# A change to a kernel

A Trainium2 kernel in raw Bass. Each change is traced through the code before it is run; then its result is given, and at the end why.

## The inputs

From the reference program:

~~~python
D_MODEL = 1024
BATCH = 1
SEQ = 1024
DEPTH = 1
DEC_BATCH = 1
DEC_SEQ = 512
PAST_LEN = 128
N_META = 16
GRID_W = 64
HEAD_DIM = 64
NA_HEADS = 8
NA_WIDTH = NA_HEADS * HEAD_DIM
NA_MAX_KH = 8
NA_KW = 16
DIFF_HEADS = 4
DIFF_WIDTH = DIFF_HEADS * 2 * HEAD_DIM
MIX_WIDTH = NA_WIDTH + DIFF_WIDTH
PROJ_WIDTH = 3 * NA_WIDTH + 3 * DIFF_WIDTH
Q_BLOCK = 128
ROPE_THETA = 10000.0
N_EXPERTS = 16
EC_CAPACITY_FACTOR = 2
D_FF_EXPERT = 2048
RMS_EPS = 1e-6
SUBLN_EPS = 1e-5
kernel_name = 'hymba_na_diffattn_ec_encoder'
_drawn_inputs = setup_inputs
def setup_inputs(seed: int = 0) -> dict:
    key = jax.random.key(seed)
    ks = jax.random.split(key, 20)
    f32 = jnp.float32
    nrm = lambda k, shape, s: jax.random.normal(k, shape, f32) * s
    return {
        'x_prompt': nrm(ks[0], (BATCH, SEQ, D_MODEL), 1.0),
        'x_sample': nrm(ks[1], (DEC_BATCH, DEC_SEQ, D_MODEL), 1.0),
        'meta_tokens': nrm(ks[2], (N_META, D_MODEL), 1.0),
        'norm_mix': 1.0 + nrm(ks[3], (DEPTH, D_MODEL), 0.01),
        'w_in': nrm(ks[4], (DEPTH, D_MODEL, PROJ_WIDTH), D_MODEL ** -0.5),
        'na_rpb': nrm(ks[5], (DEPTH, NA_HEADS, 2 * NA_MAX_KH - 1, 2 * NA_KW - 1), 0.02),
        'na_meta_bias': nrm(ks[6], (DEPTH, NA_HEADS, N_META), 0.02),
        'lambda_q1': nrm(ks[7], (DEPTH, HEAD_DIM), 0.1),
        'lambda_k1': nrm(ks[8], (DEPTH, HEAD_DIM), 0.1),
        'lambda_q2': nrm(ks[9], (DEPTH, HEAD_DIM), 0.1),
        'lambda_k2': nrm(ks[10], (DEPTH, HEAD_DIM), 0.1),
        'diff_subln': 1.0 + nrm(ks[11], (DEPTH, 2 * HEAD_DIM), 0.01),
        'w_out': nrm(ks[12], (DEPTH, MIX_WIDTH, D_MODEL), MIX_WIDTH ** -0.5),
        'norm_ffn': 1.0 + nrm(ks[13], (DEPTH, D_MODEL), 0.01),
        'w_router': nrm(ks[14], (DEPTH, D_MODEL, N_EXPERTS), D_MODEL ** -0.5),
        'w_gate': nrm(ks[15], (DEPTH, N_EXPERTS, D_MODEL, D_FF_EXPERT), D_MODEL ** -0.5),
        'w_up': nrm(ks[16], (DEPTH, N_EXPERTS, D_MODEL, D_FF_EXPERT), D_MODEL ** -0.5),
        'w_down': nrm(ks[17], (DEPTH, N_EXPERTS, D_FF_EXPERT, D_MODEL), D_FF_EXPERT ** -0.5),
        'final_norm': 1.0 + nrm(ks[18], (D_MODEL,), 0.01),
    }
def setup_inputs(seed=0):
    import zlib
    import numpy as np
    out = dict(_drawn_inputs(seed))
    spreads = {}
    factors = {'norm_mix': 4.65,
     'na_rpb': 8.0,
     'na_meta_bias': 8.0,
     'lambda_k1': 14.103,
     'lambda_q2': 5.126,
     'lambda_k2': 8.0,
     'diff_subln': 6.807,
     'norm_ffn': 4.663,
     'final_norm': 33.461,
     'lambda_q1': 4.076}
    for name, (base, spread) in spreads.items():
        noise = np.random.default_rng([zlib.crc32(name.encode()), seed]).standard_normal(out[name].shape)
        drawn = base * np.exp(spread * noise) if base else spread * noise
        out[name] = __import__('jax').numpy.asarray(drawn.astype(out[name].dtype))
    for name, factor in factors.items():
        out[name] = (out[name] * factor).astype(out[name].dtype)
    return out
~~~

## The kernel

This version passes the check below. Parts that the changes do not touch are left out, as marked.

~~~python
from contextlib import ExitStack
import numpy as np
import concourse.bass as bass
from concourse import mybir
f32 = mybir.dt.float32
f32r = mybir.dt.float32r
u32 = mybir.dt.uint32
ALU = mybir.AluOpType
ACT = mybir.ActivationFunctionType
AX = mybir.AxisListType
P = 128
D = 1024
KD = D // P
N_META = 16
# ... lines 15 to 19 left out
FULL = N_REAL // P
TAIL = 2 * N_META
# ... lines 22 to 33 left out
KH, KW = 8, 16
MASKED = -1e30
RMS_EPS, SUB_EPS = 1e-6, 1e-5
LAMBDA_INIT = 0.2
QCH = NTOK // 4
FCH = 256
# ... lines 40 to 45 left out
CREDIT = 1
# ... lines 47 to 79 left out
def build(nc, x_all, w_in, w_out, w_router, w_gate, w_up, w_down, rpb, meta_bias, lambdas, vecs,
# ... lines 81 to 85 left out
    COFF = 2 * KW - 1
# ... lines 87 to 89 left out
    with ctx:
# ... lines 91 to 105 left out
        R = Region(start)
# ... lines 107 to 114 left out
        ms = R("ms", [P, 2, 1])
        ms2 = R("ms2", [P, 2, 1])
# ... lines 117 to 131 left out
        R = Region(const_end)
# ... lines 133 to 154 left out
        R = Region(kind_off)
# ... lines 156 to 159 left out
        R = Region(kind_off)
        q_swp = R("q_swp", [P, NTOK])
        k_swp = R("k_swp", [P, NTOK])
        R = Region(kind_off)
# ... lines 164 to 167 left out
        R = Region(const_end)
# ... lines 169 to 173 left out
        R = Region(after_w)
# ... lines 175 to 181 left out
        R = Region(after_h)
# ... lines 183 to 194 left out
        R = Region(const_end)
# ... lines 196 to 198 left out
        xg = R("xg", [HS, 2, D])
# ... lines 200 to 207 left out
        ye = R("ye", [HS, 2, D])
        R = Region(const_end)
        g_fin = R("g_fin", [P, D])
        xf = R("xf", [P, FULL, D])
        yo = R("yo", [P, 2, D])
        junk3 = R("junk3", [P, 2, D])
        ps = ctx.enter_context(nc.psum_tensor("ps", [P, 8 * 512], f32))
        BANK = 512
# ... lines 216 to 222 left out
        ss_ready, ms_ready, rstd_ready = sem("ss_ready"), sem("ms_ready"), sem("rstd_ready")
        xn_ready, xT_ready, h_ready = sem("xn_ready"), sem("xT_ready"), sem("h_ready")
        h_scaled, h_hi_done = sem("h_scaled"), sem("h_hi_done")
        w_qkv_in, pj_ready = sem("w_qkv_in"), sem("pj_ready")
        wq_hi_done, wq_lo_done = sem("wq_hi_done"), sem("wq_lo_done")
        pj_evac, vt_ready, v_evac = sem("pj_evac"), sem("vt_ready"), sem("v_evac")
# ... lines 229 to 231 left out
        na_s, na_sb, na_e, na_t = sem("na_s"), sem("na_sb"), sem("na_e"), sem("na_t")
        na_et_a, na_et_d, na_o, na_mix = sem("na_et_a"), sem("na_et_d"), sem("na_o"), sem("na_mix")
# ... lines 234 to 236 left out
        df_t, df_et_a, df_et_d = sem("df_t"), sem("df_et_a"), sem("df_et_d")
        df_o, df_mix, df_sq = sem("df_o"), sem("df_mix"), sem("df_sq")
# ... lines 239 to 245 left out
        xn2_out = [sem(f"xn2_out{b}") for b in range(2)]
        ss2_ready, ms2_ready, rstd2_ready = sem("ss2_ready"), sem("ms2_ready"), sem("rstd2_ready")
        xn2_ready, h2_ready, h2_evac = sem("xn2_ready"), sem("h2_ready"), sem("h2_evac")
# ... lines 249 to 255 left out
        gu_ready, part_done, sum_done, silu_done = sem("gu_ready"), sem("part_done"), sem("sum_done"), sem("silu_done")
# ... lines 257 to 262 left out
        ss3, ms3, rstd3, y3 = sem("ss3"), sem("ms3"), sem("rstd3"), sem("y3")
        y_out = [sem(f"y_out{b}") for b in range(2)]
# ... lines 265 to 274 left out
        def apart(eng):
            eng.sem_inc(passed[eng.engine], 1)
# ... lines 277 to 281 left out
        PAIRS = FULL // 2
        w_in_v = w_in.rearrange("(k p) n -> p k n", p=P)
        w_out_v = w_out.rearrange("(k p) n -> p k n", p=P)
        def bcast(handle, off, dims):
            row = int(np.prod(handle.shape[1:]))
            return bass.AP(tensor=handle, offset=off, ap=[[row, handle.shape[0]]] + dims)
# ... lines 288 to 294 stand in the diff
            sp.dma_start(lam4[:, :, :], lambdas.partition_broadcast(P)).then_inc(const_in, 16)
            sp.dma_start(cos[:, :], rope[0]).then_inc(const_in, 16)
            sp.dma_start(sin[:, :], rope[1]).then_inc(const_in, 16)
            def load_w(kind, u, uu):
                sp.wait_ge(wq_lo_done, KD * uu + CREDIT)
# ... lines 300 to 303 left out
            with sp.Fori(0, PAIRS) as i:
                for b in range(2):
                    sp.wait_ge(xn_ready, 2 * i + CREDIT)
                    sp.dma_start(xt[:, b, :], x_all[bass.ds((2 * i + b) * P, P), :]).then_inc(x_in[b], 16)
            sp.wait_ge(xn_ready, 2 * PAIRS + CREDIT)
            sp.dma_start(xt[0:TAIL, 0, :], x_all[N_REAL:NTOK, :]).then_inc(x_in[0], 16)
# ... lines 310 to 321 left out
            for c, n, ws in runs:
                first_off = ws - c + KW - 1
                src = bass.AP(tensor=rpb.tensor, offset=first_off, ap=[[COFF, hr], [1, KW]])
                dst = bass.AP(tensor=bias_h, offset=c * row + ws, ap=[[GRID_W, hr], [1, KW]])
                if n > 1:
                    src = bass.AP(tensor=rpb.tensor, offset=first_off, ap=[[0, n], [COFF, hr], [1, KW]])
                    dst = bass.AP(tensor=bias_h, offset=c * row + ws, ap=[[row + 1, n], [GRID_W, hr], [1, KW]])
                sp.dma_start(dst, src).then_inc(diag_in, 16)
            sp.wait_ge(diag_in, 16 * len(runs))
            def load_bias(u):
                for a in range(2):
                    h = bass.ds(2 * u + a, 1)
                    lo, up = bias_d[:, h, :, :], bias_d[:, h, :, :]
                    for dst, src in (
# ... lines 336 to 340 left out
                    ):
                        sp.dma_start(dst, src.rearrange("c h t k -> c (h t) k")).then_inc(bias_in, 16)
                    sp.dma_start(bias_i[:, a, 512:528],
                                 meta_bias[h, :].rearrange("a m -> (a m)").partition_broadcast(P)).then_inc(bias_in, 16)
            def store_mix(col):
                cols = bass.ds(col, P)
                sp.dma_start(mix_d[0:N_REAL, cols].rearrange("(t p) f -> p t f", p=P), mix[:, 0:FULL, :]).then_inc(mix_out, 16)
                sp.dma_start(mix_d[N_REAL:NTOK, cols], mix[0:TAIL, FULL, :]).then_inc(mix_out, 16)
            sp.wait_ge(mask_ready, 1)
            load_bias(0)
            with sp.Fori(0, UNITS - 1) as u:
                load_w(0, u + 1, u + 1)
                sp.wait_ge(na_sb, NS * (u + 1) + CREDIT)
                load_bias(u + 1)
                sp.wait_ge(na_mix, NS * (u + 1) + CREDIT)
                store_mix(u * P)
            load_w(1, 0, UNITS)
            sp.wait_ge(na_mix, NS * UNITS + CREDIT)
            store_mix((UNITS - 1) * P)
            def df_unit(u, last):
                if not last:
                    load_w(1, u + 1, u + 1 + UNITS)
                for n, (src, dst) in enumerate(((qT, q_swp), (kT, k_swp))):
                    sp.wait_ge(pj_evac, NCH * u + NCH * UNITS + 4 * n + 4)
                    for g in range(4):
                        o = g ^ 1
                        sp.dma_start(dst[32 * g:32 * g + 32, :], src[32 * o:32 * o + 32, :]).then_inc(swp_in[n], 16)
                if last:
                    sp.wait_ge(pj_ready, NCH * 2 * UNITS + CREDIT)
                    sp.dma_start(w_out_sb[:, :, :], w_out_v).then_inc(w_out_in, 16)
                    sp.dma_start(w_rt[:, :, :], w_router).then_inc(w_out_in, 16)
                sp.wait_ge(df_mix, DS * u + DS + CREDIT)
# ... lines 373 to 376 left out
            def c_loads(T, b, rows):
                if not isinstance(T, int) or T >= 2:
                    sp.wait_ge(mT_ready, T - 1)
                sp.dma_start(mixs[0:rows, b, :], mix_d[bass.ds(T * P, rows), :]).then_inc(mixs_in[b], 16)
                if not isinstance(T, int) or T >= 2:
                    sp.wait_ge(x2_ready, T - 1)
                sp.dma_start(xr[0:rows, b, :], x_all[bass.ds(T * P, rows), :]).then_inc(xr_in[b], 16)
            def c_stores(t, b, rows):
# ... lines 385 to 387 left out
                sp.dma_start(h_d[bass.ds(t * P, rows), :], xn2[0:rows, b, :]).then_inc(xn2_out[b], 16)
# ... lines 389 to 392 left out
            with sp.Fori(0, PAIRS - 1) as i:
# ... lines 394 to 396 left out
            c_loads(FULL, 0, TAIL)
            c_stores(FULL - 2, 0, P)
            c_stores(FULL - 1, 1, P)
            c_stores(FULL, 0, TAIL)
            sp.wait_ge(lg_ready, NT)
            with sp.Fori(0, N_EXP) as e:
                one = bass.ds(e, 1)
                for n in range(PIECES):
                    sp.wait_ge(lo_done, PIECES * e + n + 1)
                    if n < GU:
                        c = n // 2
                        src = (w_gate, w_up)[n % 2][one, :, c * FCH:(c + 1) * FCH].rearrange("o (k p) f -> p (o k) f", p=P)
                        dst = raw[:, n % NRAW, :].rearrange("p (k f) -> p k f", f=FCH)
                    else:
                        c = n - GU
                        src = w_down[one, :, c * P:(c + 1) * P].rearrange("o (m p) n -> p (o m) n", p=P)
                        dst = raw[:, n % NRAW, :].rearrange("p (m n) -> p m n", n=P)
                    sp.dma_start(dst, src).then_inc(raw_in[n % NRAW], 16)
            sp.wait_ge(added, N_EXP + 1)
            sp.dma_start(g_fin[:, :], final_norm.partition_broadcast(P)).then_inc(g_in, 16)
            for n in range(PAIRS):
                sp.dma_start(xf[:, 2 * n:2 * n + 2, :],
# ... lines 419 to 425 stand in the diff
        @block.scalar
        def _(act):
            own = Chain(act_own)
            def copy(out, in_, scale=1.0):
                return act.activation(out, in_, ACT.Copy, scale=scale)
            for started in (df_sq, affT_evac):
                act.sem_inc(started, CREDIT)
            act.wait_ge(lam_dot, 2)
            act.activation(lam_e[:, :], lam_s[:, :], ACT.Exp).then_inc(lam_exp, 1)
# ... lines 435 to 441 stand in the diff
                    a_tile(b, 16 * i + 16, P)
            def h_parts(i, bs, rows):
                for b in bs:
                    act.wait_ge(h_scaled, 2 * i + b + 1 + CREDIT)
                    copy(hT_hi[:, :, bass.ds((2 * i + b) * P, rows)], h_full[:, b, :, 0:rows]).then_inc(h_hi_done, 1)
            def split_wq(uu, k):
                if k == 0:
                    act.wait_ge(w_qkv_in, 48 * (uu + 1))
                    act.wait_ge(pj_ready, NCH * uu + CREDIT)
                copy(wq_hi[:, k, :], wqkv[:, k, :]).then_inc(wq_hi_done, 1)
            a_squares(0)
            with act.Fori(1, PAIRS) as i:
                a_squares(i)
                h_parts(i - 1, (0, 1), P)
            act.wait_ge(rstd_ready, 2 * PAIRS + CREDIT)
            a_tile(0, 16 * PAIRS + 16, TAIL)
            h_parts(PAIRS - 1, (0, 1), P)
            for k in range(KD):
                split_wq(0, k)
            h_parts(PAIRS, (0,), TAIL)
            def evac(uu):
                for n, (which, c) in enumerate(CHUNKS):
                    if (which, c) == (2, 0):
                        act.wait_ge(mix_out, 32 * uu + CREDIT)
                    act.wait_ge(pj_ready, NCH * uu + n + 1 + CREDIT)
                    src = ps[:, (6 + n % 2) * BANK:(6 + n % 2) * BANK + QCH]
                    dst = (qT, kT, vT)[which]
                    copy(dst[:, c * QCH:(c + 1) * QCH], src, DH ** -0.5 if which == 0 else 1.0).then_inc(pj_evac, 1)
            act.wait_ge(fill_in, 16 * (GRID_W * NA_HEADS * ROFF * GRID_W // (P * 960)))
            with act.Fori(0, UNITS) as u:
                evac(u)
                for s in range(NS + 2):
# ... lines 474 to 483 left out
                    if s < NS:
                        a, t, rows, k0, ninth, _ = NA[s]
                        act.wait_ge(na_sb, u * NS + s + 1 + CREDIT)
                        if s >= 2:
                            act.wait_ge(na_t, u * NS + s - 1)
                        if s >= 4:
                            act.wait_ge(na_mix, u * NS + s - 3 + CREDIT)
                        cols = slice(512, 528) if k0 is None else slice(0, 592 if ninth is not None else 528)
                        act.activation(e_na[0:rows, s % 2, cols], s2[0:rows, s % 2, cols], ACT.Exp,
                                       bias=nmax[0:rows, s % 2, 0:1], scale=-1.0,
                                       accum_out=ssum[0:rows, s % 4, 0:1]).then_inc(na_e, 1)
# ... lines 495 to 498 left out
            def df_unit(u, last):
                act.wait_ge(df_sq, DS * u + CREDIT)
                evac(u + UNITS)
                for s in range(DS + 3):
# ... lines 503 to 515 left out
                    if s < DS:
# ... lines 517 to 520 left out
                        for c in range(2):
                            act.wait_ge(df_m, 2 * (u * DS + s) + c + 1)
                            act.activation(e_df[0:rows, s % 2, c, 0:w], e_df[0:rows, s % 2, c, 0:w],
                                           ACT.Exp, bias=nmax[0:rows, s % 2, c:c + 1], scale=-1.0,
                                           accum_out=ssum[0:rows, s % 4, c:c + 1]).then_inc(df_e, 1)
                    if 0 <= s - 3 < DS:
                        n = s - 3
                        t, rows, keep, k0, kt = DF[n]
                        act.wait_ge(df_mix, u * DS + n + 1 + CREDIT)
                        act.wait_ge(df_sq, u * DS + max(n - 1, 0) + CREDIT)
                        apart(act)
                        act.activation(e_sq[0:keep, n % 2, :], mix[0:keep, t, :], ACT.Square,
                                       accum_out=ms_d[0:keep, t, bass.ds(u, 1)]).then_inc(df_sq, 1)
# ... lines 534 to 537 left out
            def mix_hi(T, b, rows):
                act.wait_ge(mT_ready, T + 1)
                if not isinstance(T, int) or T >= 2:
                    act.wait_ge(o_ready, T - 1)
                for h in range(2):
                    k0 = h * KD // 2
                    src = ps[:, h * BANK:(h + 1) * BANK].rearrange("p (k r) -> p k r", r=P)
                    copy(mixT_hi[:, b, k0:k0 + KD // 2, 0:rows], src[:, :, 0:rows],
                         vec[:, 2 * KD + k0:2 * KD + k0 + 1]).then_inc(mixT_hi_done, 1)
            def softmax_rows(t, b, rows):
                act.wait_ge(lg_max, t + 1)
                act.activation(lg_e[0:rows, b, :], ps[0:rows, 6 * BANK:6 * BANK + N_EXP], ACT.Exp,
                               bias=nmax[0:rows, b, 0:1], accum_out=ssum[0:rows, b, 0:1]).then_inc(lg_exp, 1)
# ... lines 551 to 576 stand in the diff
            c_slot(FULL - 2, 0, TAIL)
            c_slot(FULL - 1, 1, 0)
            c_slot(FULL, 0, 0)
            def split_hi(e, n):
# ... lines 581 to 600 left out
            def expert(e, last):
                for m in range(NF):
                    i = NF * e + m
                    act.wait_ge(gu_ready, i + 1)
                    act.wait_ge(sum_done, i + CREDIT)
                    src = ps[:, 2 * (m % 2) * BANK:2 * (m % 2 + 1) * BANK].rearrange("p (j n) -> p j n", j=2)
                    copy(part[:, m % 2, :, :], src[:, :, SLOTS:2 * SLOTS]).then_inc(part_done, 1)
# ... lines 608 to 611 left out
                    act.wait_ge(sum_done, i + 2 + CREDIT)
# ... lines 613 to 628 left out
            act.sem_inc(ye_a, 1)
# ... lines 630 to 632 left out
            with act.Fori(0, N_EXP - 1) as e:
                expert(e, False)
            expert(N_EXP - 1, True)
            for n in range(PAIRS):
# ... lines 637 to 647 stand in the diff
            dve.memset(mask_fill[:, :], MASKED).then_inc(fill_ready, 1)
            dve.wait_ge(const_in, 16 * 5)
            for n in range(2):
                dve.tensor_tensor_reduce(out=lam_t[:, n, :], in0=lam4[:, 2 * n, :], in1=lam4[:, 2 * n + 1, :],
                                         scale=1.0, scalar=0.0, op0=ALU.mult, op1=ALU.add,
                                         accum_out=lam_s[:, n:n + 1]).then_inc(lam_dot, 1)
            dve.wait_ge(lam_exp, 1)
            own.mark(dve.tensor_tensor(neglam[:, :], lam_e[:, 1:2], lam_e[:, 0:1], ALU.subtract))
            own.settle(dve)
            own.mark(dve.tensor_scalar(neglam[:, :], neglam[:, :], -LAMBDA_INIT, None, ALU.add))
# ... lines 658 to 666 stand in the diff
                                      ALU.mult).then_inc(xn_ready, 1)
            def a_scale(i, bs, rows):
                for b in bs:
                    dve.wait_ge(xT_ready, 2 * i + b + 1 + CREDIT)
                    src = ps[:, 2 * b * BANK:(2 * b + 2) * BANK].rearrange("p (k r) -> p k r", r=P)
                    dve.tensor_tensor(h_full[:, b, :, 0:rows], src[:, :, 0:rows],
                                      bcast(vec, 0, [[1, KD], [0, rows]]), ALU.mult).then_inc(h_scaled, 1)
            def h_parts(i, bs, rows):
                for b in bs:
# ... lines 676 to 679 left out
            def split_wq(uu, k):
                dve.wait_ge(wq_hi_done, KD * uu + k + 1)
                dve.tensor_tensor(wq_lo[:, k, :], wqkv[:, k, :], wq_hi[:, k, :].bitcast(f32),
                                  ALU.subtract).then_inc(wq_lo_done, 1)
            a_norm(0, (0, 1), P)
            a_scale(0, (0, 1), P)
            with dve.Fori(1, PAIRS) as i:
# ... lines 687 to 690 left out
            a_norm(PAIRS, (0,), TAIL)
            h_parts(PAIRS - 1, (0, 1), P)
# ... lines 693 to 695 left out
            a_scale(PAIRS, (0,), TAIL)
            h_parts(PAIRS, (0,), TAIL)
# ... lines 698 to 701 left out
            def evac_v(uu):
                for g in range(4):
                    dve.wait_ge(vt_ready, 4 * uu + g + 1)
                    src = ps[:, (4 + g % 2) * BANK:(5 + g % 2) * BANK].rearrange("p (j n) -> p j n", n=P)
                    if g < 3:
                        dve.tensor_copy(v[:, 4 * g:4 * g + 4, :], src).then_inc(v_evac, 1)
                    else:
                        dve.tensor_copy(v[0:TAIL, 4 * g, :], src[0:TAIL, 0, :]).then_inc(v_evac, 1)
            def na_mix_part(u, n):
# ... lines 711 to 718 left out
                dve.tensor_scalar(mix[0:rows, t, a * DH:(a + 1) * DH], ps[0:rows, off:off + DH],
                                  rec[0:rows, n % 4, 0:1], None, ALU.mult).then_inc(na_mix, 1)
            per = NS + sum(1 for x in NA if x[3] is not None)
            with dve.Fori(0, UNITS) as u:
                own.enter(u, per)
                dve.wait_ge(bias_in, 16 * 12 * (u + 1))
                for s in range(NS + 3):
# ... lines 726 to 737 left out
                    if s < NS:
# ... lines 739 to 743 left out
                        def add_bias(c, w, bias, init, acc):
                            return dve.tensor_tensor_reduce(
                                out=s2[0:rows, s % 2, c:c + w], in0=ps[0:rows, c0 + c:c0 + c + w], in1=bias,
                                scale=-1.0, scalar=init, op0=ALU.add, op1=ALU.min, accum_out=acc)
                        m = nmax[0:rows, s % 2, 0:1]
                        apart(dve)
                        if k0 is None:
                            add_bias(512, 16, bias_i[0:rows, a, 512:528], 3e38, m).then_inc(na_sb, 1)
                        elif ninth is not None:
                            own.mark(dve.memset(mx0[:, s % 2, :], 3e38))
                            add_bias(0, 592, bias_i[:, a, :], 3e38, m).then_inc(na_sb, 1)
                        else:
                            own.mark(add_bias(512, 16, bias_i[:, a, 512:528], 3e38, mx0[:, s % 2, :]))
                            own.settle(dve)
                            apart(dve)
                            add_bias(0, 512, bias_e[:, a, r0 - 1:r0 + 7, :].rearrange("p t k -> p (t k)"),
                                     mx0[:, s % 2, :], m).then_inc(na_sb, 1)
# ... lines 761 to 770 left out
            def df_unit(u, turn, last):
# ... lines 772 to 779 left out
                for t0, nt, rows in ((0, FULL, P), (FULL, 1, TAIL)):
                    src = ps[0:rows, 0:2 * BANK].rearrange("p (c n) -> p c n", c=2)
                    own.mark(dve.tensor_scalar(nsm[0:rows, :, t0 * N_META:(t0 + nt) * N_META],
                                               src[:, :, t0 * N_META:(t0 + nt) * N_META], -1.0, None, ALU.mult))
                own.settle(dve)
                dve.sem_inc(df_msn, 1)
                for t0, nt, rows in ((0, FULL, P), (FULL, 1, TAIL)):
# ... lines 787 to 791 left out
                for s in range(DS + 4):
# ... lines 793 to 797 left out
                    if 0 <= s - 2 < DS:
# ... lines 799 to 806 left out
                        dve.tensor_copy(et_df[0:N_META, n % 2, 8 * P:8 * P + rows],
                                        ps[0:N_META, 6 * BANK:6 * BANK + rows]).then_inc(df_et_d, 1)
                    if 0 <= s - 1 < DS:
# ... lines 810 to 816 left out
                        own.mark(dve.tensor_scalar(sr[0:rows, b, :], rec[0:rows, n % 4, 1:2], ssum[0:rows, n % 4, 0:1],
                                                   neglam[0:rows, :], ALU.mult, ALU.mult))
                        own.settle(dve)
                        dve.scalar_tensor_tensor(out=e_df[0:rows, b, 0, 0:w], in0=e_df[0:rows, b, 1, 0:w],
                                                 scalar=sr[0:rows, b, :], in1=e_df[0:rows, b, 0, 0:w],
                                                 op0=ALU.mult, op1=ALU.add).then_inc(df_c, 1)
                    if s < DS:
# ... lines 824 to 828 left out
                        for c in range(2):
                            dve.wait_ge(df_s, 2 * (u * DS + s) + c + 1)
                            dve.tensor_scalar(e_df[0:rows, s % 2, c, 0:kt * P],
                                              ps[0:rows, 2 * c * BANK:2 * c * BANK + kt * P], -1.0,
                                              nmm[0:rows, c, t:t + 1], ALU.mult, ALU.min,
                                              accum_out=nmax[0:rows, s % 2, c:c + 1]).then_inc(df_m, 1)
                    if s == 0:
                        evac_v(u + UNITS)
                    if 0 <= s - 3 < DS:
# ... lines 838 to 845 left out
                        dve.tensor_scalar(mix[0:keep, t, :],
                                          ps[0:keep, 7 * BANK:7 * BANK + P],
                                          rec[0:keep, n % 4, 0:1], None, ALU.mult).then_inc(df_mix, 1)
# ... lines 849 to 854 left out
            dve.tensor_scalar(ms_d[:, :, :], ms_d[:, :, :], 1.0 / (P * keep2), SUB_EPS / keep2, ALU.mult, ALU.add).then_inc(sub_ms, 1)
# ... lines 856 to 859 left out
            def heads_scaled(T, b, rows):
                dve.wait_ge(mixs_in[b], 8 * (T - b) + 16)
                heads = mixs[0:rows, b, NA_W:D].rearrange("p (h f) -> p h f", f=P)
                dve.tensor_tensor(heads, heads, rstd_d[0:rows, bass.ds(T, 1), :]
                                  .rearrange("p o (h f) -> p (o h) f", f=1).to_broadcast([rows, UNITS, P]),
                                  ALU.mult).then_inc(mixs_d, 1)
            def mix_lo(T, b, rows):
                for h in range(2):
                    dve.wait_ge(mixT_hi_done, 2 * T + h + 1)
                    k0 = h * KD // 2
                    src = ps[:, h * BANK:(h + 1) * BANK].rearrange("p (k r) -> p k r", r=P)
                    ks = slice(k0, k0 + KD // 2)
                    dve.scalar_tensor_tensor(out=mixT_lo[:, b, ks, 0:rows], in0=src[:, :, 0:rows],
                                             scalar=vec[:, 2 * KD + k0:2 * KD + k0 + 1],
                                             in1=mixT_hi[:, b, ks, 0:rows].bitcast(f32),
                                             op0=ALU.mult, op1=ALU.subtract).then_inc(mT_evac, 1)
            def residual(T, b, rows):
                dve.wait_ge(o_ready, T + 1)
                dve.wait_ge(xr_in[b], 8 * (T - b) + 16)
                if not isinstance(T, int) or T >= 2:
                    dve.wait_ge(x2_out[b], 8 * (T - b))
                    dve.wait_ge(xn2_ready, T - 1)
# ... lines 882 to 892 stand in the diff
            def softmax_rows(t, b, rows):
                dve.wait_ge(lg_ready, t + 1)
                dve.tensor_reduce(nmax[0:rows, b, 0:1], ps[0:rows, 6 * BANK:6 * BANK + N_EXP], AX.X, ALU.max,
                                  negate=True).then_inc(lg_max, 1)
                dve.wait_ge(lg_exp, t + 1)
                own.mark(dve.reciprocal(rec[0:rows, b, 0:1], ssum[0:rows, b, 0:1]))
                own.settle(dve)
                dve.tensor_scalar(lg_a[0:rows, b, :], lg_e[0:rows, b, :], rec[0:rows, b, 0:1], None,
# ... lines 901 to 916 stand in the diff
                own.enter(i, 2)
                for b in range(2):
                    c_slot(2 * i + b, b, P)
                own.leave(PAIRS - 1)
            c_slot(FULL - 2, 0, TAIL)
# ... lines 922 to 939 left out
            for p0, first, meta0, cap, s0 in ((0, 0, N_REAL, CAP_P, 0), (32, N_PROMPT, N_REAL + N_META, CAP_S, CAP_P)):
                lanes = slice(p0, p0 + N_EXP)
                shift = first - N_META
                own.mark(dve.tensor_scalar(top_m[lanes, 0:cap], top_f[lanes, 0:cap], float(N_META),
                                           float(meta0 - shift), ALU.is_lt, ALU.mult))
                own.settle(dve)
                own.mark(dve.scalar_tensor_tensor(out=slot_r[:, s0:s0 + cap], in0=top_f[lanes, 0:cap],
                                                  scalar=float(shift), in1=top_m[lanes, 0:cap],
                                                  op0=ALU.add, op1=ALU.add))
# ... lines 949 to 967 left out
            def xe_lo_part(turn):
                for k in range(KD):
                    dve.wait_ge(xe_hi_done, turn * KD + 2 * (k // 2) + 2)
                    off = (k // 2) * BANK + (k % 2) * SLOTS
                    dve.scalar_tensor_tensor(out=xe[:, k, 1, :], in0=ps[:, off:off + SLOTS],
                                             scalar=vec[:, KD + k:KD + k + 1], in1=xe[:, k, 0, :].bitcast(f32),
                                             op0=ALU.mult, op1=ALU.subtract).then_inc(xe_lo_done, 1)
            def result_rows(e, half):
# ... lines 976 to 978 left out
                dve.tensor_scalar(ye[:, 1, half * 512:(half + 1) * 512], ps[0:HS, 7 * BANK:8 * BANK],
                                  gate_cur[:, 1:2], None, ALU.mult).then_inc(ye_d, 1)
            def expert(e, last):
# ... lines 982 to 985 left out
                for m in range(NF):
                    i = NF * e + m
                    dve.wait_ge(part_done, i + 1)
                    src = ps[:, 2 * (m % 2) * BANK:2 * (m % 2 + 1) * BANK].rearrange("p (j n) -> p j n", j=2)
                    dve.tensor_tensor(gusum[:, m % 2, :, :], src[:, :, 0:SLOTS], part[:, m % 2, :, :],
                                      ALU.add).then_inc(sum_done, 1)
# ... lines 992 to 996 left out
                    dve.tensor_tensor(hf[:, m % 2, :], sil[:, m % 2, :], gusum[:, m % 2, 1, :],
                                      ALU.mult).then_inc(hf_done, 1)
                hidden_lo(e, NF - 1)
                split_lo(e, NF - 1 + LEAD - 1)
                for d in range(KD):
# ... lines 1002 to 1010 left out
                    dve.tensor_tensor(yT[:, d, :], ps[:, off:off + SLOTS], y_part[:, d % 2, :],
                                      ALU.add).then_inc(yT_done, 1)
                result_rows(e, 1)
            dve.sem_inc(lo_done, NRAW)
            dve.sem_inc(sum_done, 1)
            dve.sem_inc(yT_done, 1)
            dve.sem_inc(ye_d, 1)
# ... lines 1018 to 1020 left out
            with dve.Fori(0, N_EXP - 1) as e:
                expert(e, False)
            expert(N_EXP - 1, True)
# ... lines 1024 to 1032 stand in the diff
                                             scalar=rstd[:, b, :], in1=g_fin[:, :], op0=ALU.mult,
# ... lines 1034 to 1040 stand in the diff
                for b in bs:
                    pe.wait_ge(xn_ready, 2 * i + b + 1 + CREDIT)
                    pe.wait_ge(h_scaled, 2 * i + CREDIT)
                    for k in range(KD):
                        off = 2 * b * BANK + k * P
                        ins = pe.transpose(ps[:, off:off + rows], xn[0:rows, b, k * P:(k + 1) * P], ident[0:rows, 0:rows])
                    ins.then_inc(xT_ready, 1)
            with pe.Fori(0, PAIRS) as i:
                a_tiles(i, (0, 1), P)
            a_tiles(PAIRS, (0,), TAIL)
            def project(uu, before):
                pe.wait_ge(wq_lo_done, KD * uu + KD + CREDIT)
                for n, (which, c) in enumerate(CHUNKS):
# ... lines 1054 to 1065 left out
                    ins.then_inc(pj_ready, 1)
# ... lines 1067 to 1069 left out
            def v_rows(uu, g, chunk):
                pe.wait_ge(pj_evac, NCH * uu + 8 + chunk + 1)
                if g >= 2:
                    pe.wait_ge(v_evac, 4 * uu + g - 1 + CREDIT)
                for t in range(4 * g, min(4 * g + 4, NT)):
                    rows = P if t < FULL else TAIL
# ... lines 1076 to 1081 left out
            with pe.Fori(0, UNITS) as u:
                pe.wait_ge(na_mix, NS * u + CREDIT)
                def scores(s):
                    a, t, rows, k0, ninth, _ = NA[s]
                    if s >= 2:
                        pe.wait_ge(na_sb, u * NS + s - 1 + CREDIT)
                    if rows < P:
                        apart(pe)
# ... lines 1090 to 1104 left out
                pe.wait_ge(v_evac, 4 * (u + 1) + CREDIT)
                for s in range(1, NS + 2):
                    if s < NS:
                        scores(s)
                    if 0 <= s - 1 < NS:
# ... lines 1110 to 1116 left out
                        if rows < P:
                            apart(pe)
# ... lines 1119 to 1127 left out
                    if 0 <= s - 2 < NS:
# ... lines 1129 to 1133 left out
                        if n >= 2:
                            pe.wait_ge(na_mix, u * NS + n - 1 + CREDIT)
                        if rows < P:
                            apart(pe)
# ... lines 1138 to 1254 left out
            def affinities_to_columns(t, b, rows):
                pe.wait_ge(lg_aff, t + 1)
                if rows < P:
                    apart(pe)
# ... lines 1259 to 1264 left out
            def c_slot(t, b, ahead):
                rows = P if ahead or b else TAIL
                h2_to_columns(t, b, rows)
                if ahead:
                    heads_to_columns(t + 2, b, ahead)
                logits(t, b, rows)
                if ahead:
                    project_out(t + 2, b, 0, ahead)
                affinities_to_columns(t, b, rows)
                if ahead:
                    project_out(t + 2, b, 1, ahead)
            with pe.Fori(0, PAIRS - 1) as i:
                for b in range(2):
                    c_slot(2 * i + b, b, P)
            c_slot(FULL - 2, 0, TAIL)
# ... lines 1280 to 1282 left out
            for n, src in enumerate((slot_r, slot_g)):
                for hh in range(2):
                    off = (2 * n + hh) * P
                    ins = pe.transpose(ps[0:HS, off:off + N_EXP], src[:, hh * HS:(hh + 1) * HS], ident[0:N_EXP, 0:N_EXP])
# ... lines 1287 to 1298 left out
            def expert(e, last):
                pe.wait_ge(xe_lo_done, KD * (e + 1))
                for m in range(NF):
                    i = NF * e + m
                    pe.wait_ge(sum_done, i + CREDIT)
# ... lines 1304 to 1313 left out
                for d in range(KD):
# ... lines 1315 to 1325 left out
                    if d == 3 and not last:
                        pe.wait_ge(sum_done, NF * (e + 1) + 1 + CREDIT)
# ... lines 1328 to 1341 left out
            pe.sem_inc(dn_ready, KD)
# ... lines 1343 to 1346 left out
        @block.gpsimd
        def _(pool):
            def rsqrt(out, in_, expo):
                return pool.tensor_tensor(out, in_, expo, ALU.pow)
# ... lines 1351 to 1373 stand in the diff
                                 idxT[:, :, bass.ds(turn, 1)]).then_inc(idx_cp, 1)
                pool.wait_ge(idx_cp, turn + 1)
                apart(pool)
                for hh in range(2):
# ... lines 1378 to 1380 left out
            def scatter(e):
# ... lines 1382 to 1384 left out
                for hh, done in ((0, ye_a), (1, ye_d)):
                    pool.wait_ge(done, 2 * (e + 1) + 1)
                    apart(pool)
                    pool.indirect_dma_start(
                        out=acc_d, out_offset=bass.IndirectOffsetOnAxis(ap=idx_scatter[:, hh:hh + 1], axis=0),
                        in_=ye[:, hh, :], in_offset=None, compute_op=ALU.add).then_inc(scatter_out, 16)
                pool.wait_ge(scatter_out, 32 * (e + 1))
                pool.sem_inc(added, 1)
            pool.sem_inc(added, 1)
            gather(0)
            with pool.Fori(0, N_EXP - 1) as e:
                pool.wait_ge(xgT_ready, (KD // 2) * (e + 1))
                gather(e + 1)
# ... lines 1398 to 1404 stand in the diff
    from concourse.bass_utils import run_bass_kernel_spmd
    a = {n: np.ascontiguousarray(x) for n, x in inputs.items()}
    nc = bacc.Bacc("TRN2", target_bir_lowering=False, num_devices=1)
    meta_pos = np.arange(N_META)
# ... lines 1409 to 1414 left out
    arrays = {
# ... lines 1416 to 1425 left out
        "vecs": np.concatenate([a["norm_mix"][0].reshape(KD, P).T, a["norm_ffn"][0].reshape(KD, P).T, ones,
# ... lines 1427 to 1433 left out
    out = nc.dram_tensor(_OUT, (N_REAL, D), f32, kind="ExternalOutput").ap()
# ... lines 1435 to 1438 left out
~~~

## The check

Each version is built for the chip and then run in the instruction-level simulator with its race detector on. The run must end, and the outputs must be finite and agree with the reference within bounds. A version can fail by a data race, a semaphore race, a deadlock, NaN or inf, wrong values, a read of memory that it has not written, or a refusal by the build. The simulator fills memory that was never written with NaN and refuses most reads of bytes that still belong to an earlier tile. The race detector takes semaphore waits and drains, with what follows from them, as order. Queue order serves between TensorE's matmuls and transposes, except in the row-tile case below; on another engine it does not order a compute instruction's write after an earlier compute instruction's read, whatever the distance. It also counts as data races, when nothing orders them, two engines on one PSUM bank and 32-partition quadrant, reads included; two matmuls from different row tiles of one tiling mode into one bank and quadrant; and two Pool instructions in which different Q7 cores both read or both write the same 16 partitions, the cores being counted from each operand's start partition. A wait on an engine's compute instruction covers its earlier compute instructions. Most reads of SBUF or PSUM bytes last written under another tensor's name are refused, padding included.

## Change 1, to the kernel above

~~~diff
--- before.py
+++ after.py
@@ -288,7 +288,8 @@
         @block.sync
         def _(sp):
             for b in range(2):
-                sp.sem_inc(y_out[b], CREDIT)
+                for done in (xn2_out[b], y_out[b]):
+                    sp.sem_inc(done, CREDIT)
             sp.sem_inc(mix_out, CREDIT)
             sp.dma_start(ident[:, :], ident_in).then_inc(const_in, 16)
             sp.dma_start(vec[:, :], vecs).then_inc(const_in, 16)
@@ -419,7 +420,7 @@
                              acc_d[2 * n * P:(2 * n + 2) * P, :].rearrange("(t p) d -> p t d", p=P)).then_inc(xf_in[n], 16)
             with sp.Fori(0, PAIRS) as i:
                 for b in range(2):
-                    sp.wait_ge(y3, 2 * i + b + 1)
+                    sp.wait_ge(y3, 2 * i + b + 1 + CREDIT)
                     sp.dma_start(y[bass.ds((2 * i + b) * P, P), :], yo[:, b, :]).then_inc(y_out[b], 16)
             for b in range(2):
                 sp.wait_ge(y_out[b], 16 * PAIRS + CREDIT)
@@ -435,7 +436,7 @@
             def a_tile(b, count, rows):
                 act.wait_ge(x_in[b], count)
                 act.activation(junk[0:rows, b, :], xt[0:rows, b, :], ACT.Square,
-                               accum_out=ms[0:rows, b, :]).then_inc(ss_ready, 1)
+                               scale=D ** -0.5, accum_out=ms[0:rows, b, :]).then_inc(ss_ready, 1)
             def a_squares(i):
                 for b in range(2):
                     act.wait_ge(rstd_ready, 2 * i + CREDIT)
@@ -551,26 +552,31 @@
                 act.wait_ge(affT_ready, t + 1)
                 copy(aff_all[:, bass.ds(t * P, rows)],
                      ps[0:N_EXP, 6 * BANK + 128:6 * BANK + 128 + rows]).then_inc(affT_evac, 1)
-            def norm2(T, b, rows):
+            def squares2(T, b, rows):
                 act.wait_ge(x2_ready, T + 1)
                 if not isinstance(T, int) or T >= 2:
                     act.wait_ge(rstd2_ready, T - 1)
                 act.activation(junk2[0:rows, b, :], x2[0:rows, b, :], ACT.Square,
-                               accum_out=ms2[0:rows, b, :]).then_inc(ss2_ready, 1)
+                               scale=D ** -0.5, accum_out=ms2[0:rows, b, :]).then_inc(ss2_ready, 1)
+            def normed(T, b, rows):
                 act.wait_ge(rstd2_ready, T + 1)
-                if not isinstance(T, int) or T >= 2:
-                    act.wait_ge(xn2_out[b], 8 * (T - b))
-                    act.wait_ge(h2_ready, T - 1)
+                act.wait_ge(xn2_out[b], 8 * (T - b) + CREDIT)
+                if not isinstance(T, int) or T >= 1:
+                    act.wait_ge(h2_ready, T - 1 + CREDIT)
                 copy(xn2[0:rows, b, :], x2[0:rows, b, :], rstd[0:rows, b, :]).then_inc(xn2_ready, 1)
-            for b in range(2):
-                mix_hi(b, b, P)
-                norm2(b, b, P)
+            mix_hi(0, 0, P)
+            squares2(0, 0, P)
+            mix_hi(1, 1, P)
+            normed(0, 0, P)
+            squares2(1, 1, P)
             def c_slot(t, b, ahead):
                 if ahead:
                     mix_hi(t + 2, b, ahead)
+                if ahead or b:
+                    normed(t + 1, 1 - b, P if ahead else TAIL)
                 softmax_rows(t, b, P if ahead or b else TAIL)
                 if ahead:
-                    norm2(t + 2, b, ahead)
+                    squares2(t + 2, b, ahead)
             with act.Fori(0, PAIRS - 1) as i:
                 for b in range(2):
                     c_slot(2 * i + b, b, P)
@@ -637,11 +643,12 @@
                 act.wait_ge(xf_in[n], 16)
                 for b in range(2):
                     act.wait_ge(rstd3, 2 * n + CREDIT)
-                    act.activation(junk3[:, b, :], xf[:, 2 * n + b, :], ACT.Square, accum_out=ms2[:, b, :]).then_inc(ss3, 1)
+                    act.activation(junk3[:, b, :], xf[:, 2 * n + b, :], ACT.Square,
+                                   scale=D ** -0.5, accum_out=ms2[:, b, :]).then_inc(ss3, 1)
         @block.vector
         def _(dve):
             own = Chain(dve_own)
-            for started in (xn_ready, h_scaled, wq_lo_done, v_evac, na_sb, na_mix, df_et_d, df_mix, sum_done,
+            for started in (xn_ready, h_scaled, wq_lo_done, v_evac, na_sb, na_mix, df_et_d, df_mix, y3, sum_done,
                             yT_done):
                 dve.sem_inc(started, CREDIT)
             dve.memset(half_neg[:, :], -0.5).then_inc(consts_dve, 1)
@@ -658,9 +665,6 @@
             own.flat()
             def a_norm(i, bs, rows):
                 for b in bs:
-                    dve.wait_ge(ss_ready, 2 * i + b + 1)
-                    dve.tensor_scalar(ms[0:rows, b, :], ms[0:rows, b, :], 1.0 / D, RMS_EPS,
-                                      ALU.mult, ALU.add).then_inc(ms_ready, 1)
                     dve.wait_ge(rstd_ready, 2 * i + b + 1 + CREDIT)
                     dve.wait_ge(xT_ready, 2 * i + CREDIT)
                     dve.tensor_scalar(xn[0:rows, b, :], xt[0:rows, b, :], rstd[0:rows, b, :], None,
@@ -882,11 +886,8 @@
                 off = (2 + 2 * b) * BANK
                 dve.tensor_tensor(x2[0:rows, b, :], ps[0:rows, off:off + D], xr[0:rows, b, :],
                                   ALU.add).then_inc(x2_ready, 1)
-                dve.wait_ge(ss2_ready, T + 1)
-                dve.tensor_scalar(ms2[0:rows, b, :], ms2[0:rows, b, :], 1.0 / D, RMS_EPS,
-                                  ALU.mult, ALU.add).then_inc(ms2_ready, 1)
             def h2_columns(t, b, rows):
-                dve.wait_ge(h2_ready, t + 1)
+                dve.wait_ge(h2_ready, t + 1 + CREDIT)
                 src = ps[:, 6 * BANK:8 * BANK].rearrange("p (k r) -> p k r", r=P)
                 dve.tensor_tensor(h2T[:, b, :, 0:rows], src[:, :, 0:rows],
                                   bcast(vec, KD, [[1, KD], [0, rows]]), ALU.mult).then_inc(h2_evac, 1)
@@ -901,16 +902,18 @@
                                   ALU.mult).then_inc(lg_aff, 1)
             for b in range(2):
                 heads_scaled(b, b, P)
+            for b in range(2):
                 mix_lo(b, b, P)
                 residual(b, b, P)
+            heads_scaled(2, 0, P)
             def c_slot(t, b, ahead):
                 rows = P if ahead or b else TAIL
-                if ahead:
-                    heads_scaled(t + 2, b, ahead)
                 h2_columns(t, b, rows)
                 if ahead:
                     mix_lo(t + 2, b, ahead)
                 softmax_rows(t, b, rows)
+                if ahead == P:
+                    heads_scaled(t + 3, 1 - b, P)
                 if ahead:
                     residual(t + 2, b, ahead)
             with dve.Fori(0, PAIRS - 1) as i:
@@ -1024,9 +1027,6 @@
             dve.wait_ge(g_in, 16)
             with dve.Fori(0, PAIRS) as i:
                 for b in range(2):
-                    dve.wait_ge(ss3, 2 * i + b + 1)
-                    dve.tensor_scalar(ms2[:, b, :], ms2[:, b, :], 1.0 / D, RMS_EPS, ALU.mult, ALU.add).then_inc(ms3, 1)
-                for b in range(2):
                     dve.wait_ge(rstd3, 2 * i + b + 1 + CREDIT)
                     dve.wait_ge(y_out[b], 16 * i + CREDIT)
                     dve.scalar_tensor_tensor(out=yo[:, b, :], in0=xf[:, bass.ds(2 * i + b, 1), :].rearrange("p o d -> p (o d)"),
@@ -1034,7 +1034,7 @@
                                              op1=ALU.mult).then_inc(y3, 1)
         @block.tensor
         def _(pe):
-            for started in (xT_ready, pj_ready):
+            for started in (xT_ready, pj_ready, h2_ready):
                 pe.sem_inc(started, CREDIT)
             pe.wait_ge(const_in, 16 * 5)
             def a_tiles(i, bs, rows):
@@ -1351,23 +1351,26 @@
             for started in (rstd_ready, rstd3):
                 pool.sem_inc(started, CREDIT)
             pool.wait_ge(consts_dve, 1)
-            def stats(i, bs, rows, ready, src, done):
+            def stats(i, bs, rows, ready, src, eps_in, done):
                 for b in bs:
                     pool.wait_ge(ready, 2 * i + b + 1)
+                    apart(pool)
+                    pool.tensor_scalar(src[0:rows, b, :], src[0:rows, b, :], RMS_EPS, None, ALU.add).then_inc(eps_in, 1)
+                    pool.wait_ge(eps_in, 2 * i + b + 1)
                     rsqrt(rstd[0:rows, b, :], src[0:rows, b, :], half_neg[0:rows, 0:1]).then_inc(done, 1)
             with pool.Fori(0, PAIRS) as i:
-                stats(i, (0, 1), P, ms_ready, ms, rstd_ready)
-            stats(PAIRS, (0,), TAIL, ms_ready, ms, rstd_ready)
+                stats(i, (0, 1), P, ss_ready, ms, ms_ready, rstd_ready)
+            stats(PAIRS, (0,), TAIL, ss_ready, ms, ms_ready, rstd_ready)
             pool.wait_ge(sub_ms, 1)
             rsqrt(rstd_d[:, :, :].rearrange("p t u -> p (t u)"), ms_d[:, :, :].rearrange("p t u -> p (t u)"),
                   bcast(half_neg, 0, [[0, NT * UNITS]])).then_inc(sub_rstd, 1)
             with pool.Fori(0, PAIRS) as i:
-                stats(i, (0, 1), P, ms2_ready, ms2, rstd2_ready)
-            stats(PAIRS, (0,), TAIL, ms2_ready, ms2, rstd2_ready)
+                stats(i, (0, 1), P, ss2_ready, ms2, ms2_ready, rstd2_ready)
+            stats(PAIRS, (0,), TAIL, ss2_ready, ms2, ms2_ready, rstd2_ready)
             pool.wait_ge(idx_ready, 1)
             for b in range(2):
                 full = 16 * (PAIRS + (1 - b))
-                pool.wait_ge(xn2_out[b], full)
+                pool.wait_ge(xn2_out[b], full + CREDIT)
                 pool.wait_ge(x2_out[b], full)
             def gather(turn):
                 pool.tensor_copy(idx_gather[:, :].rearrange("p (h o) -> p h o", o=1),
@@ -1398,7 +1401,8 @@
                 scatter(e)
             scatter(N_EXP - 1)
             with pool.Fori(0, PAIRS) as i:
-                stats(i, (0, 1), P, ms3, ms2, rstd3)
+                pool.wait_ge(y3, 2 * i + CREDIT)
+                stats(i, (0, 1), P, ss3, ms2, ms3, rstd3)
 _OUT = "y_dram"
 def kernel(**inputs):
     import concourse.bacc as bacc
~~~

### Trace

1. Inventory, in the diff's order.
- SP start: `xn2_out[b]` joins `y_out[b]` in receiving CREDIT (1).
- SP end: the wait on `y3` gains CREDIT.
- `a_tile`: Square with `scale=D ** -0.5`, accumulating into `ms`.
- ACT phase C: `norm2` is split into `squares2` (junk2, ms2) and `normed` (xn2), with normed one slot later; waits on `xn2_out` and `h2_ready` gain CREDIT.
- ACT end: junk3/ms2 with the scale.
- DVE: `y3` gets its credit; the mean/eps instructions on ms and ms2 are removed three times, with their waits on ss_ready, ss2_ready, ss3; `h2_columns` waits with CREDIT; `heads_scaled` moves to t+3.
- PE: `h2_ready` gets its credit.
- Pool: `stats` adds eps in place, waits on its own increment, then does the power; the `xn2_out` wait is shifted; the final loop waits on `y3`.

2. Arithmetic. D ** -0.5 = 1/32 exactly, so each square is x*x/1024 and the accumulator holds the mean. Pool then adds RMS_EPS, as DVE's `1.0 / D, RMS_EPS` did. Power-of-two scaling leaves the mantissas alone. All three Square sites in the diff have the scale, and `stats` serves all three. Values agree.

3. New Pool instruction: `tensor_scalar(src, src, RMS_EPS, None, ALU.add)` on [rows,1] in SBUF, no PSUM. The next Pool instruction reads its result. The Trainium skill's GPSIMD page says consecutive Pool instructions are no barrier between cores; here `pool.wait_ge(eps_in, 2 * i + b + 1)` stands between. ms_ready goes 1, 2, ..., 13 with Pool as its only incrementer: i=0,b=0 waits 1; i=5,b=1 waits 12; tail waits 13. All operands start at partition 0, so core shares agree. Ordered.

4. Phase A, removed waits. The old ms_ready wait also told Pool that DVE had finished reading rstd[b] of pair i-1. Does anything replace it? Pool waits ss_ready 2i+b+1; ACT's square waited `x_in[b]` 16i+16; SP issued that load only after `xn_ready >= 2 * i + CREDIT`, thus after DVE's xn of pair i-1. For i=1: xn_ready 3 means two real increments, covering rstd[0] and rstd[1]. The tail waits 2*6+1 = 13, likewise. The chain replaces it.
DVE no longer waits ss_ready, but rstd_ready 2i+b+2 follows Pool's wait on ss_ready, which follows x_in. xt is therefore landed, and ACT's read is before SP's reload. ms rewrite: ACT waits rstd_ready 2i+1, so both Pool accesses of the last pair are complete.

5. Phase C sizes: FULL=12, PAIRS=6, NT=13. ACT order: squares2(0), mix_hi(1), normed(0), squares2(1), then slot t does mix_hi(t+2), normed(t+1), softmax(t), squares2(t+2). Slots 0 to 9 normalise 1 to 10; slot 10 has ahead=TAIL, which is truthy, so normed(11) gets P rows; slot 11 (ahead 0, b=1) does normed(12,0,TAIL); slot 12 (b=0, ahead 0) does none. Squares: 0, 1, then 2 to 11, and 12 with TAIL. Each tile occurs once.

6. rstd[b] and ms2[b]. Pool's write of rstd for T waits ss2_ready T+1, from squares2(T), which ACT issues after normed(T-2); a wait on an engine's compute instruction covers its earlier compute instructions. ms2 rewrite: squares2(T) waits rstd2_ready T-1, so Pool's stats(T-2) is done, its in-place write included. At the first tile, ss2_ready 1 follows DVE's residual(0), later than DVE's phase A reads of rstd.

7. xn2[b]. Slot b=0 calls normed(2i+1, 1): xn2_out[1] >= 16i+1. Slot b=1 calls normed(2i+2, 0): xn2_out[0] >= 16i+17. At i=0 these are 1 and 17: credit alone, then store 0. Last: T=12 waits 97 = six stores + 1. h2_ready: T=1 waits 1, T=2 waits 2 (PE's transpose of tile 0), T=12 waits 12 (tile 10). Could different increments meet a wait on xn2_out? Each store needs its normed, which awaited the previous store, so only one is in flight, and SP's credit comes before any. Pool's final waits become 113 and 97: seven and six stores plus 1. DVE waits h2_ready t+2, which is t+1 real transposes.

8. x2[b]: DVE's residual(T) waits xn2_ready T-1, hence normed(T-2), with squares2(T-2) earlier on ACT, and x2_out. Safe despite the later xn2 write.

9. heads_scaled at T=t+3. Prologue gives 0, 1, 2; slots 0 to 9 give 3 to 12; slot 10 has ahead=TAIL, not P, so none. Thirteen in all. In slot 9 the call is heads_scaled(12, 0, P) though tile 12 has 32 rows. Does it touch unwritten or raced bytes? mixs rows 32..127 hold tile 10's data under the same name. SP's tile 12 load waited mT_ready 11, so PE finished tile 10, and DVE waits mixs_in[0] 8*12+16 = 112, seven loads. rstd_d is written over all partitions by the full-range power from ms_d, which the DVE full-range instruction already reads; with SUB_EPS added it is finite. The tail rows loaded by `c_loads(FULL, 0, TAIL)` are what the TAIL calls consume; the extra products are idle. The index 12 is within NT=13. Harmless.

10. Deadlock around those moves. heads_scaled(2) waits mixs_in[0] 32; SP needs mT_ready 1 (PE on tile 0), and possibly a store of tile 0 needing normed(0), which needs residual(0) and Pool, and mix_hi(1) ahead of it on ACT, fed by heads_scaled(1). SP's loop body 394 to 396 is left out; either order of load and store works: even stores(t+1) before loads(t+3) needs normed(t+1), whose needs are residual(t+1) of slot t-1 and mix_hi(t+2), fed by heads_scaled(t+2) of slot t-1. Slot 9: loads(12) needs tile 10's transposes (PE slot 8) and stores(9), normed in slot 8. PE h2_to_columns(t) needs normed(t), ACT slot t-1, which needs h2 of t-2. DVE's softmax(t) needs ACT past normed(t+1), which needs Pool and squares2(t+1) only. No cycle.

11. PSUM banks 6 and 7: PE's transposes of t+1 must follow ACT's copy of tile t. PE's lines are left out; normed now comes later on ACT than before, so no order from xn2_ready weakens. Banks 0 to 5 keep DVE's order mix_lo(T) after residual(T-2).

12. DVE chain count: `own.enter(i, 2)` counts one mark per softmax; heads_scaled and residual mark nothing, so two per trip stays right.

13. Final phase. rstd[b] is rewritten by Pool after `y3 >= 2 * i + CREDIT`: i=0 waits 1, i=5 waits 11, ten real reads done. DVE's xf read follows rstd3, from ss3, from xf_in[n]. ms2 is rewritten by ACT after rstd3 2n+1. SP's store waits y3 2i+b+2, its own tile. Pool at i needs y3 from pair i-1, which needs y_out of pair i-2, stored on y3 counts already reached: no loop.

14. Weighing. No fault is found. The riskiest new access is Pool's rewrite of rstd in phase A without DVE's ms_ready; `sp.wait_ge(xn_ready, 2 * i + CREDIT)` through x_in and ss_ready closes it. Residual risk lies in left-out lines that could wait on the credited semaphores. The forecast is a pass.

Verdict before the run: it passes the check (chance of passing: 88 in 100).

### Result

The version passed the check.

## Why change 1 passed

A near version failed with a data race:

~~~text
RaceCondition: Single-core race (core 0)
WRITE(rstd_59) without proper synchronization with prior op READ(rstd_59) which is DVE instruction #3029, but this WRITE is only synchronized with DVE instructions through #3028.
[cut]
~~~

From that version to this one:

~~~diff
--- before.py
+++ after.py
@@ -421,5 +421,5 @@
             with sp.Fori(0, PAIRS) as i:
                 for b in range(2):
-                    sp.wait_ge(y3, 2 * i + b + 1)
+                    sp.wait_ge(y3, 2 * i + b + 1 + CREDIT)
                     sp.dma_start(y[bass.ds((2 * i + b) * P, P), :], yo[:, b, :]).then_inc(y_out[b], 16)
             for b in range(2):
@@ -649,5 +649,5 @@
         def _(dve):
             own = Chain(dve_own)
-            for started in (xn_ready, h_scaled, wq_lo_done, v_evac, na_sb, na_mix, df_et_d, df_mix, sum_done,
+            for started in (xn_ready, h_scaled, wq_lo_done, v_evac, na_sb, na_mix, df_et_d, df_mix, y3, sum_done,
                             yT_done):
                 dve.sem_inc(started, CREDIT)
@@ -1402,4 +1402,5 @@
             scatter(N_EXP - 1)
             with pool.Fori(0, PAIRS) as i:
+                pool.wait_ge(y3, 2 * i + CREDIT)
                 stats(i, (0, 1), P, ss3, ms2, ms3, rstd3)
 _OUT = "y_dram"
~~~

The place most easily broken is the last phase's reuse of `rstd`. Pool writes `rstd[b]`, and DVE reads it in the `scalar_tensor_tensor` that makes `yo`. In the passing kernel before the change, Pool waited on `ms3`. DVE raised `ms3` only after its reads of the previous pair, so that wait also released `rstd`. The change deletes those DVE instructions, and Pool now waits on `ss3` from ACT. ACT waits only for `xf_in[n]` and `rstd3`, and `xf` has its own slot for each tile, so no reload passes DVE's progress on, unlike `xt` in phase A.

`pool.wait_ge(y3, 2 * i + CREDIT)` restores the order. At i=1 it needs 3, the credit plus both reads of pair 0; at i=5 it needs 11, the credit plus ten reads. The near version lacks this wait, and the message names a WRITE of `rstd_59` against a READ by DVE #3029 that is ordered only through #3028. The credit lets i=0 through, and SP's store wait is shifted by the same 1 so that it still follows its own tile.

The deciding rule comes from the message: a write needs synchronization with the earlier read on another engine. The Trainium skill's overview likewise says engines order each other only by semaphores. A chip run: not run.

The trace in hindsight. The forecast was right. Step 13 decided it: Pool rewrites `rstd` after `y3 >= 2 * i + CREDIT`, and i=5 waits 11, ten real reads. One clause of step 10 is false: `normed(t+1)` does not need Pool and `squares2(t+1)` only, since it also waits on `xn2_out` and `h2_ready` for tile t-1. Both belong to an earlier tile, so the conclusion of no cycle stands. Step 14 ranked the phase A rewrite as riskiest; the near run shows the last phase is where the removed `ms3` wait had to be replaced, a place step 13 had already closed. Step 10 leaned on the left-out SP loop body, step 11 on left-out PE lines, and step 12 on the chain helper's unprinted code. The pass settles their doubts for the simulator: no deadlock, no bank race, no miscounted chain.

To carry over. When an instruction that sat between two engines is removed, check whether its semaphore also told the writer that the reader had finished with a reused buffer, separately in each phase, since a reload that supplies the order in one phase may be missing in another.
